# A change to a kernel

A Trainium2 kernel in Tile. Each change is traced through the code before it is run; then its result is given, and at the end why.

## The inputs

From the reference program:

~~~python
D_MODEL = 1024
BATCH = 1
SEQ = 512
DEPTH = 1
HEAD_DIM = 64
RWKV_HEADS = 8
ATTN_HEADS = 8
RWKV_WIDTH = RWKV_HEADS * HEAD_DIM
ATTN_WIDTH = ATTN_HEADS * HEAD_DIM
D_MIX = RWKV_WIDTH + ATTN_WIDTH
DECAY_RANK = 64
ICLR_RANK = 64
MOBA_BLOCK = 256
MOBA_TOPK = 3
Q_CHUNK = 32
RMS_EPS = 1e-6
GN_EPS = 64e-5
NEG = -1e30
N_RWKV_COLS = 3 * RWKV_WIDTH + DECAY_RANK + ICLR_RANK
N_ATTN_COLS = 3 * ATTN_WIDTH
D_IN_PROJ = N_RWKV_COLS + N_ATTN_COLS + D_MIX
RWKV_SPLITS = (RWKV_WIDTH, 2 * RWKV_WIDTH, 3 * RWKV_WIDTH, 3 * RWKV_WIDTH + DECAY_RANK)
kernel_name = "hymba_rwkv7_moba_alibi_sandwich"
_drawn_inputs = setup_inputs
def setup_inputs(seed: int = 0) -> dict:
    key = jax.random.key(seed)
    ks = jax.random.split(key, 16)
    L, D = DEPTH, D_MODEL
    nrm = jax.random.normal
    return {
        "x": nrm(ks[0], (BATCH, SEQ, D), jnp.float32),
        "g_pre": 1.0 + 0.05 * nrm(ks[1], (L, D), jnp.float32),
        "w_in": nrm(ks[2], (L, D, D_IN_PROJ), jnp.float32) * D ** -0.5,
        "tshift_mu": jax.random.uniform(ks[3], (L, N_RWKV_COLS), jnp.float32),
        "w0": jax.random.uniform(ks[4], (L, RWKV_WIDTH), jnp.float32, -6.0, 1.0),
        "w2": nrm(ks[5], (L, DECAY_RANK, RWKV_WIDTH), jnp.float32) * 0.5 * DECAY_RANK ** -0.5,
        "a0": 0.1 * nrm(ks[6], (L, RWKV_WIDTH), jnp.float32),
        "a2": nrm(ks[7], (L, ICLR_RANK, RWKV_WIDTH), jnp.float32) * 0.5 * ICLR_RANK ** -0.5,
        "k_k": 0.85 + 0.05 * nrm(ks[8], (L, RWKV_WIDTH), jnp.float32),
        "k_a": 1.0 + 0.05 * nrm(ks[9], (L, RWKV_WIDTH), jnp.float32),
        "r_k": 0.1 * nrm(ks[10], (L, RWKV_HEADS, HEAD_DIM), jnp.float32),
        "lnx_w": 1.0 + 0.05 * nrm(ks[11], (L, RWKV_WIDTH), jnp.float32),
        "lnx_b": 0.02 * nrm(ks[12], (L, RWKV_WIDTH), jnp.float32),
        "w_out": nrm(ks[13], (L, D_MIX, D), jnp.float32) * D_MIX ** -0.5,
        "g_post": 1.0 + 0.05 * nrm(ks[14], (L, D), jnp.float32),
    }
def setup_inputs(seed=0):
    import zlib
    import numpy as np
    out = dict(_drawn_inputs(seed))
    spreads = {}
    factors = {'w2': 3.408, 'lnx_b': 4.393}
    for name, (base, spread) in spreads.items():
        noise = np.random.default_rng([zlib.crc32(name.encode()), seed]).standard_normal(out[name].shape)
        drawn = base * np.exp(spread * noise) if base else spread * noise
        out[name] = __import__('jax').numpy.asarray(drawn.astype(out[name].dtype))
    for name, factor in factors.items():
        out[name] = (out[name] * factor).astype(out[name].dtype)
    return out
~~~

## The kernel

This version passes the check below. Lines that stand in the diff are not repeated here, as marked.

~~~python
import math
from contextlib import ExitStack
import concourse.bass as bass
import concourse.tile as tile
from concourse import mybir
from concourse.masks import make_identity
from concourse._compat import with_exitstack
F32 = mybir.dt.float32
F32R = mybir.dt.float32r
AF = mybir.ActivationFunctionType
ALU = mybir.AluOpType
AX = mybir.AxisListType
PSUM = bass.MemoryType.PSUM
DRAM = bass.MemoryType.DRAM
# ... lines 15 to 23 stand in the diff
GN_EPS = 64e-5
NEG = -1e30
HALF_DECAY = 0.5 * math.exp(-0.5)
MU, W0, A0, KK, KA, LNW, LNB, RK, GP = 0, 13, 17, 21, 25, 29, 33, 37, 41
NPRM = 49
@with_exitstack
def hybrid_layer(ctx, tc, x, g_pre, w_in, tshift_mu, w0, w2, a0, a2, k_k, k_a, r_k,
                 lnx_w, lnx_b, w_out, g_post, out):
    nc = tc.nc
# ... lines 33 to 70 stand in the diff
    bones = cst.tile([128, 128], F32, name="bones")
# ... lines 72 to 87 stand in the diff
    nc.vector.memset(eps[:, 0:1], RMS_EPS)
    nc.vector.memset(eps[:, 1:2], GN_EPS)
    dist = cst.tile([128, T], F32, name="dist")
    nc.gpsimd.iota(dist, pattern=[[1, T]], base=128 - T, channel_multiplier=-1,
                   allow_small_or_imprecise_dtypes=True)
# ... lines 93 to 99 stand in the diff
    nc.vector.tensor_scalar(omm, prm[:, MU:MU + 13], -1.0, 1.0, ALU.mult, ALU.add)
    hprm = cst.tile([128, 16], F32, name="hprm")
    nc.vector.tensor_scalar(hprm[:, 0:8], prm[:, W0:W0 + 8], 0.5, None, ALU.mult)
    nc.vector.tensor_scalar(hprm[:, 8:12], prm[:, KA:KA + 4], 0.5, None, ALU.mult)
# ... lines 104 to 140 stand in the diff
            for k in range(KT):
                nc.tensor.matmul(ps, w[:, k * 128:(k + 1) * 128], h[:, k, :], start=(n == 0), stop=(n == 23))
                n += 1
        return ps
    def shifted(c0, m, name):
        ps = proj(c0)
        t = t2(name)
# ... lines 148 to 160 stand in the diff
        thw = t2("thw")
        nc.scalar.activation(thw, ps, AF.Tanh, scale=0.5, bias=hprm[:, p:p + 1])
        ps = mps("ps_za")
        nc.tensor.matmul(ps, lora[64:128, 128 * p:128 * p + 128], wa[64:128, :], start=True, stop=True)
        tha = t2("tha")
# ... lines 166 to 390 stand in the diff
                nc.scalar.activation(PT[:, 0:n], ps[:, 0:n], AF.Copy)
            ps = mps("ps_o")
# ... lines 393 to 485 stand in the diff
def kernel(**inputs):
    import numpy as _np
    import concourse.bacc as _bacc
    import concourse.tile as _tile
    from concourse import mybir as _mybir
    from concourse.bass_utils import run_bass_kernel_spmd as _run
    nc = _bacc.Bacc("TRN2", target_bir_lowering=False, num_devices=1)
    arrays, args = {}, []
    for name in _INS:
        a = _np.ascontiguousarray(inputs[name])
        arrays[f"in_{name}_dram"] = a
        args.append(nc.dram_tensor(f"in_{name}_dram", a.shape, _mybir.dt.from_np(a.dtype), kind="ExternalInput").ap())
    for i, (shape, dtype) in enumerate(_OUTS):
        dt = _mybir.dt.from_np(_np.dtype(dtype))
        args.append(nc.dram_tensor(f"out_{i}_dram", shape, dt, kind="ExternalOutput").ap())
    with _tile.TileContext(nc) as tc:
        hybrid_layer(tc, *args)
    r = _run(nc, [arrays], core_ids=[0])
    got = tuple(r.results[0][f"out_{i}_dram"] for i in range(len(_OUTS)))
    return got[0]
~~~

## The check

Each version is built for the chip and then run in the instruction-level simulator with its race detector on. The run must end, and the outputs must be finite and agree with the reference within bounds. A version can fail by a data race, a semaphore race, a deadlock, NaN or inf, wrong values, a read of memory that it has not written, or a refusal by the build. The simulator fills memory that was never written with NaN and refuses most reads of bytes that still belong to an earlier tile. Tile gives a tile its slot at its first write; tiles of one tag take their slots in the order in which the code first writes them, while other ready work may be reordered; a deadlock over slots is found when the kernel is built.

## Change 1, to the kernel above

~~~diff
--- before.py
+++ after.py
@@ -15,9 +15,10 @@
 T = 512
 D = 1024
 HD = 64
-C = 32
+C = 64
 NCH = T // C
 NP = 4
+NH = 8
 KT = D // 128
 NB = T // 128
 RMS_EPS = 1e-6
@@ -33,38 +34,38 @@
     cst = ctx.enter_context(tc.tile_pool(name="cst", bufs=1))
     big = ctx.enter_context(tc.tile_pool(name="big", bufs=1))
     wp = ctx.enter_context(tc.tile_pool(name="wp", bufs=2))
-    tp = ctx.enter_context(tc.tile_pool(name="tp", bufs=12))
+    tp = ctx.enter_context(tc.tile_pool(name="tp", bufs=6))
     sm = ctx.enter_context(tc.tile_pool(name="sm", bufs=2))
-    dr = ctx.enter_context(tc.tile_pool(name="dr", bufs=2, space=DRAM))
+    dr = ctx.enter_context(tc.tile_pool(name="dr", bufs=1, space=DRAM))
     pp = ctx.enter_context(tc.tile_pool(name="pp", bufs=2, space=PSUM))
     pm = ctx.enter_context(tc.tile_pool(name="pm", bufs=3, space=PSUM))
     pc = ctx.enter_context(tc.tile_pool(name="pc", bufs=3, space=PSUM))
-    slots = {n: big.tile([128, 2048], F32, tag=n, name=n) for n in
-             ("AR0", "AR1", "Am0", "Am1", "BT0", "BT1", "BK", "UV", "V", "aq", "ak", "ya")}
+    names = ["Am0", "Am1", "Am2", "Am3", "AR0", "AR1", "BT0", "BT1", "UV0", "UV1", "BK", "BQ", "V", "qk"]
+    slots = {n: big.tile([128, 2048], F32, tag=n, name=n) for n in names}
     def slot(name, *dims):
         letters = "abcd"[:len(dims)]
         kw = dict(zip(letters, dims))
         return slots[name].rearrange(f"p ({' '.join(letters)}) -> p {' '.join(letters)}", **kw)
-    def t2(name, shape=(128, T), tag="t", bufs=7):
-        return tp.tile(list(shape), F32, tag=tag, name=name, bufs=bufs)
-    def mps(name, shape=(128, 512)):
-        return pm.tile(list(shape), F32, tag="m", name=name)
-    def cps(name, shape):
+    def reslot(name, *dims):
+        return big.tile([128, *dims], F32R, tag=name, name="r_" + name)
+    def t2(name, *dims):
+        return tp.tile([128, *(dims or (T,))], F32, tag="t", name=name)
+    def mps(name):
+        return pm.tile([128, 512], F32, tag="m", name=name)
+    def cps(name, *shape):
         return pc.tile(list(shape), F32, tag="c", name=name)
+    def small(name, *shape, bufs=2):
+        return sm.tile(list(shape), F32, name=name, tag=name, bufs=bufs)
     xt = x[0].rearrange("(b p) d -> p b d", p=128)
-    xsb = []
+    xsb = [slot(f"Am{b}", 2, D) for b in range(NB)]
     for b in range(NB):
-        xs = wp.tile([128, D], F32, tag="wraw", name="xs", bufs=2)
-        nc.sync.dma_start(xs, xt[:, b, :])
-        xsb.append(xs)
-    rows = cst.tile([NPRM, 128], F32, name="rows")
-    for src, at, n in ((tshift_mu, MU, 13), (w0, W0, 4), (a0, A0, 4), (k_k, KK, 4), (k_a, KA, 4),
-                       (lnx_w, LNW, 4), (lnx_b, LNB, 4), (g_pre, GP, 8)):
+        nc.sync.dma_start(xsb[b][:, 0, :], xt[:, b, :])
+    rows = t2("rows", 128)
+    for src, at, n in ((g_pre, GP, 8), (tshift_mu, MU, 13), (w0, W0, 4), (a0, A0, 4), (k_k, KK, 4),
+                       (k_a, KA, 4), (lnx_w, LNW, 4), (lnx_b, LNB, 4)):
         nc.sync.dma_start(rows[at:at + n, :], src[0].rearrange("(a p) -> a p", p=128))
     nc.sync.dma_start(rows[RK:RK + 4, :], r_k[0].rearrange("(a e) j -> a (e j)", e=2))
     lora = cst.tile([128, 512], F32, name="lora")
-    nc.sync.dma_start(lora[0:64, :], w2[0])
-    nc.sync.dma_start(lora[64:128, :], a2[0])
     win = w_in[0].rearrange("(k p) c -> p k c", p=128)
     ident = cst.tile([128, 128], F32, name="ident")
     make_identity(nc, ident)
@@ -72,16 +73,14 @@
     nc.vector.memset(bones, 0.0)
     nc.vector.memset(bones[0:64, 0:64], 1.0)
     nc.vector.memset(bones[64:128, 64:128], 1.0)
-    mask = cst.tile([128, 4, 32], F32, name="mask")
-    nc.vector.memset(mask, 0.0)
-    for g in range(4):
-        for half in range(2):
-            blk = mask[32 * g:32 * g + 32, 2 * half + (g % 2), :]
-            nc.vector.memset(blk, 1.0)
-            nc.gpsimd.affine_select(out=blk, in_=blk, pattern=[[1, 32]],
-                                    compare_op=ALU.is_gt if half == 0 else ALU.is_ge,
+    mask = cst.tile([128, 2, C], F32, name="mask")
+    nc.vector.memset(mask, 1.0)
+    for g in range(2):
+        for i, op in enumerate((ALU.is_gt, ALU.is_ge)):
+            blk = mask[64 * g:64 * g + 64, i, :]
+            nc.gpsimd.affine_select(out=blk, in_=blk, pattern=[[1, C]], compare_op=op,
                                     fill=0.0, base=0, channel_multiplier=-1)
-    keep = cst.tile([128, NCH, C], F32, name="keep")
+    keep = cst.tile([128, 2 * NCH, 32], F32, name="keep")
     nc.vector.memset(keep, 1.0)
     nc.vector.memset(keep[:, :, 0:1], 0.0)
     eps = cst.tile([128, 2], F32, name="eps")
@@ -93,7 +92,7 @@
     nc.gpsimd.affine_select(out=dist, in_=dist, pattern=[[-1, T]], compare_op=ALU.is_ge,
                             fill=256.0 * NEG, base=T - 128, channel_multiplier=1)
     ps = mps("ps_prm")
-    nc.tensor.transpose(ps[:, 0:NPRM], rows, ident[0:NPRM, 0:NPRM])
+    nc.tensor.transpose(ps[:, 0:NPRM], rows[0:NPRM, :], ident[0:NPRM, 0:NPRM])
     prm = cst.tile([128, NPRM], F32, name="prm")
     nc.vector.tensor_copy(prm, ps[:, 0:NPRM])
     omm = cst.tile([128, 13], F32, name="omm")
@@ -104,37 +103,28 @@
     nc.vector.tensor_scalar(hprm[:, 12:16], prm[:, KA:KA + 4], -0.5, 1.0, ALU.mult, ALU.add)
     def col(i):
         return prm[:, i:i + 1]
-    xhi = big.tile([128, KT, T], F32R, tag="xh", name="xhi", bufs=2)
-    xlo = big.tile([128, KT, T], F32R, tag="xh", name="xlo", bufs=2)
-    scaled = []
+    xhi = big.tile([128, KT, T], F32R, name="xhi")
+    xlo = big.tile([128, KT, T], F32R, name="xlo")
     for b in range(NB):
-        sq = slot(("AR0", "AR1")[b // 2], 2, D)[:, b % 2, :]
-        ss = sm.tile([128, 1], F32, name="ss", bufs=4)
-        nc.scalar.activation(sq, xsb[b], AF.Square, accum_out=ss)
-        rs = sm.tile([128, 1], F32, name="rs", bufs=4)
-        nc.scalar.activation(rs, ss, AF.Sqrt, scale=1.0 / D, bias=eps[:, 0:1])
-        rr = sm.tile([128, 1], F32, name="rr", bufs=4)
-        nc.vector.reciprocal(rr, rs)
-        xn = slot(("Am0", "Am1")[b // 2], 2, D)[:, b % 2, :]
-        nc.vector.tensor_scalar(xn, xsb[b], rr, None, ALU.mult)
-        scaled.append(xn)
+        ss = small("ss", 128, 1, bufs=4)
+        nc.scalar.activation(xsb[b][:, 1, :], xsb[b][:, 0, :], AF.Square, accum_out=ss)
+        nc.scalar.activation(ss, ss, AF.Sqrt, scale=1.0 / D, bias=eps[:, 0:1])
+        nc.vector.reciprocal(ss, ss)
+        nc.vector.tensor_scalar(xsb[b][:, 1, :], xsb[b][:, 0, :], ss, None, ALU.mult)
     for k in range(KT):
         ps = mps("ps_x")
         for b in range(NB):
-            nc.tensor.transpose(ps[:, b * 128:(b + 1) * 128], scaled[b][:, k * 128:(k + 1) * 128], ident)
+            nc.tensor.transpose(ps[:, b * 128:(b + 1) * 128], xsb[b][:, 1, k * 128:(k + 1) * 128], ident)
         nc.scalar.activation(xhi[:, k, :], ps, AF.Copy, scale=col(GP + k))
         nc.vector.scalar_tensor_tensor(xlo[:, k, :], ps, col(GP + k), xhi[:, k, :].bitcast(F32),
                                        ALU.mult, ALU.subtract)
-    def split_w(src):
-        raw = wp.tile([128, 1024], F32, tag="wraw", name="wraw", bufs=2)
-        nc.sync.dma_start(raw.rearrange("p (k c) -> p k c", k=src.shape[1]) if len(src.shape) == 3 else raw, src)
-        hi = wp.tile([128, 1024], F32R, tag="whi", name="whi", bufs=2)
-        lo = wp.tile([128, 1024], F32R, tag="wlo", name="wlo", bufs=2)
+    def proj(c0):
+        raw = wp.tile([128, 1024], F32, tag="wraw", name="wraw")
+        nc.sync.dma_start(raw.rearrange("p (k c) -> p k c", k=KT), win[:, :, c0:c0 + 128])
+        hi = wp.tile([128, 1024], F32R, tag="whi", name="whi")
+        lo = wp.tile([128, 1024], F32R, tag="wlo", name="wlo")
         nc.scalar.activation(hi, raw, AF.Copy)
         nc.gpsimd.tensor_sub(lo, raw, hi.bitcast(F32))
-        return hi, lo
-    def proj(c0):
-        hi, lo = split_w(win[:, :, c0:c0 + 128])
         ps = pp.tile([128, T], F32, tag="p", name="ps_proj")
         n = 0
         for w, h in ((hi, xhi), (hi, xlo), (lo, xhi)):
@@ -148,13 +138,16 @@
         nc.scalar.activation(t, ps, AF.Copy, scale=omm[:, m:m + 1])
         nc.vector.scalar_tensor_tensor(t[:, 1:T], ps[:, 0:T - 1], col(MU + m), t[:, 1:T], ALU.mult, ALU.add)
         return t
+    AR = [slot(f"AR{p // 2}", 2, NCH, 2, C)[:, p % 2] for p in range(NP)]
+    Am = [slot(f"Am{p}", 2, NCH, 2, C) for p in range(NP)]
+    BT = [slot(f"BT{p // 2}", 2, NCH, 128)[:, p % 2] for p in range(NP)]
+    UV = [slot(f"UV{c // 4}", 4, NH, HD)[:, c % 4] for c in range(NCH)]
+    dec = cst.tile([128, NP, NCH], F32, name="dec")
+    bonus = [cst.tile([128, T], F32, name=f"bonus{p}") for p in range(NP)]
     wa = cst.tile([128, T], F32, name="wa")
-    lo_t = shifted(1536, 12, "lora_t")
-    nc.scalar.activation(wa[0:64, :], lo_t[0:64, :], AF.Tanh)
-    nc.vector.tensor_copy(wa[64:128, :], lo_t[64:128, :])
-    bonus = [None] * NP
-    yfeat = [None] * NP
-    def rwkv_prep(p, UV, q):
+    def flat(m):
+        return m.rearrange("p a b -> p (a b)")
+    def rwkv_prep(p):
         k = shifted(512 + 128 * p, 4 + p, "k")
         ps = mps("ps_zw")
         nc.tensor.matmul(ps, lora[0:64, 128 * p:128 * p + 128], wa[0:64, :], start=True, stop=True)
@@ -166,225 +159,227 @@
         nc.scalar.activation(tha, ps, AF.Tanh, scale=0.5, bias=hprm[:, 4 + p:5 + p])
         nc.vector.tensor_scalar(thw, thw, -HALF_DECAY, -HALF_DECAY, ALU.mult, ALU.add)
         L = t2("L")
-        nc.vector.tensor_tensor_scan(L, keep.rearrange("p a b -> p (a b)"), thw, 0.0, ALU.mult, ALU.add)
-        E = sm.tile([128, NCH, C + 1], F32, name="E", bufs=1)
-        nc.gpsimd.memset(E[:, :, 0:1], 1.0)
-        Lv = L.rearrange("p (a b) -> p a b", b=C)
-        nc.scalar.activation(E[:, :, 1:C + 1], Lv, AF.Exp)
+        nc.vector.tensor_tensor_scan(L, flat(keep), thw, 0.0, ALU.mult, ALU.add)
+        L4 = L.rearrange("p (c h t) -> p c h t", h=2, t=32)
+        hl = small("hl", 128, NCH, 1)
+        nc.vector.tensor_copy(hl, L4[:, :, 0, 31:32])
+        nc.vector.tensor_tensor(L4[:, :, 0, :], L4[:, :, 0, :], hl.to_broadcast([128, NCH, 32]), ALU.subtract)
+        dl = small("dl", 128, NCH, 1)
+        nc.vector.tensor_add(dl[:, 0:NCH - 1], L4[:, 0:NCH - 1, 1, 31:32], hl[:, 1:NCH])
+        nc.scalar.activation(dec[:, p, 0:NCH - 1], dl[:, 0:NCH - 1, 0], AF.Exp)
+        E = small("E", 128, NCH, C + 1, bufs=1)
+        nc.scalar.activation(E[:, :, 0:1], hl, AF.Exp, scale=-1.0)
+        nc.scalar.activation(E[:, :, 1:C + 1], L.rearrange("p (c t) -> p c t", t=C), AF.Exp)
         en = t2("en")
         nc.scalar.activation(en, L, AF.Exp, scale=-1.0)
-        dec = sm.tile([128, NCH], F32, name="dec", bufs=4)
-        nc.vector.tensor_copy(dec.rearrange("p (a b) -> p a b", b=1), E[:, :, C:C + 1])
         sq = t2("ksq")
         nc.scalar.activation(sq, k, AF.Square, scale=col(KK + p))
         ps = mps("ps_ss")
         for b in range(NB):
             nc.tensor.matmul(ps[:, 2 * b:2 * b + 2], sq[:, 128 * b:128 * b + 128], bones[:, 0:128:64],
                              start=True, stop=True)
-        n2 = sm.tile([128, 2 * NB], F32, name="n2", bufs=2)
+        n2 = small("n2", 128, 2 * NB)
         nc.vector.tensor_scalar(n2, ps[:, 0:2 * NB], 1e-24, None, ALU.max)
-        n1 = sm.tile([128, 2 * NB], F32, name="n1", bufs=2)
-        nc.scalar.activation(n1, n2, AF.Sqrt)
-        rn = t2("rn", (128, 2 * NB, 64))
-        nc.vector.reciprocal(n2, n1)
-        nc.vector.tensor_copy(rn, n2.unsqueeze(2).to_broadcast([128, 2 * NB, 64]))
+        nc.scalar.activation(n2, n2, AF.Sqrt)
+        nc.vector.reciprocal(n2, n2)
+        rn = t2("rn", 2 * NB, HD)
+        nc.vector.tensor_copy(rn, n2.unsqueeze(2).to_broadcast([128, 2 * NB, HD]))
         ps = mps("ps_rn")
         for b in range(NB):
-            nc.tensor.transpose(ps[:, 128 * b:128 * b + 128],
-                                rn[:, 2 * b:2 * b + 2, :].rearrange("p a b -> p (a b)"), ident)
+            nc.tensor.transpose(ps[:, 128 * b:128 * b + 128], flat(rn[:, 2 * b:2 * b + 2, :]), ident)
         kkn = t2("kkn")
         nc.vector.scalar_tensor_tensor(kkn, k, col(KK + p), ps, ALU.mult, ALU.mult)
+        v3 = lambda t: t.rearrange("p (c t) -> p c t", t=C)
+        BK = slot("BK", 2, NCH, 2, C)[:, p % 2]
+        nc.vector.scalar_tensor_tensor(AR[p][:, :, 0, :], v3(kkn), -1.0, E[:, :, 0:C], ALU.mult, ALU.mult)
+        nc.vector.tensor_mul(kkn, kkn, en)
         g = t2("g")
         nc.vector.tensor_scalar(g, tha, hprm[:, 8 + p:9 + p], hprm[:, 12 + p:13 + p], ALU.mult, ALU.add)
-        kp = t2("kp")
-        nc.vector.tensor_mul(kp, k, g)
+        nc.vector.tensor_mul(k, k, g)
         nc.vector.tensor_scalar(tha, tha, 0.5, 0.5, ALU.mult, ALU.add)
-        kb = t2("kb")
-        nc.vector.tensor_mul(kb, kkn, en)
+        nc.vector.tensor_mul(BK[:, :, 0, :], v3(kkn), v3(tha))
+        nc.vector.tensor_mul(BK[:, :, 1, :], v3(k), v3(en))
         r = shifted(128 * p, p, "r")
-        AR = slot(f"AR{q}", NCH, 4, C)
-        BK = slot("BK", NCH, 4, C)
-        v4 = lambda t: t.rearrange("p (a b) -> p a b", b=C)
-        for e in range(2):
-            h = slice(64 * e, 64 * e + 64)
-            for M in (AR, BK):
-                nc.gpsimd.memset(M[h, :, 1 - e:4:2, :], 0.0)
-            nc.vector.tensor_mul(BK[h, :, e, :], v4(kb)[h], v4(tha)[h])
-            nc.vector.tensor_mul(BK[h, :, 2 + e, :], v4(kp)[h], v4(en)[h])
-            nc.vector.scalar_tensor_tensor(AR[h, :, e, :], v4(kkn)[h], -1.0, E[h, :, 0:C], ALU.mult, ALU.mult)
-            nc.vector.tensor_mul(AR[h, :, 2 + e, :], v4(r)[h], E[h, :, 1:C + 1])
-        rk = t2("rk")
-        nc.vector.scalar_tensor_tensor(rk, r, col(RK + p), kp, ALU.mult, ALU.mult)
-        Am = slot(f"Am{q}", NCH, 4, C)
-        BT = slot(f"BT{q}", NCH, 128)
-        for c0 in range(0, NCH, 4):
-            ps = mps("ps_A")
-            for c in range(4):
-                nc.tensor.matmul(ps[:, 128 * c:128 * c + 128], BK[:, c0 + c].rearrange("p a b -> p (a b)"),
-                                 AR[:, c0 + c].rearrange("p a b -> p (a b)"), start=True, stop=True)
-            nc.vector.tensor_mul(Am[:, c0:c0 + 4].rearrange("p c a b -> p c (a b)"),
-                                 ps.rearrange("p (c n) -> p c n", c=4),
-                                 mask.rearrange("p a b -> p (a b)").unsqueeze(1).to_broadcast([128, 4, 128]))
+        nc.vector.tensor_mul(AR[p][:, :, 1, :], v3(r), E[:, :, 1:C + 1])
+        nc.vector.scalar_tensor_tensor(r, r, col(RK + p), k, ALU.mult, ALU.mult)
+        msk = flat(mask).unsqueeze(1).to_broadcast([128, 4, 128])
+        for c0 in (0, 4):
+            for e in range(2):
+                h = slice(64 * e, 64 * e + 64)
+                ps = mps("ps_A")
+                for c in range(4):
+                    nc.tensor.matmul(ps[:, 128 * c:128 * c + 128], flat(BK[h, c0 + c]), flat(AR[p][h, c0 + c]),
+                                     start=True, stop=True)
+                nc.vector.tensor_mul(Am[p][:, e, c0:c0 + 4].rearrange("p c a b -> p c (a b)"),
+                                     ps.rearrange("p (c n) -> p c n", c=4), msk)
             ps = mps("ps_BT")
             for c in range(4):
-                nc.tensor.transpose(ps[:, 128 * c:128 * c + 128],
-                                    BK[:, c0 + c].rearrange("p a b -> p (a b)"), ident)
-            nc.scalar.activation(BT[:, c0:c0 + 4, :], ps.rearrange("p (c n) -> p c n", c=4), AF.Copy)
+                nc.tensor.transpose(ps[:, 128 * c:128 * c + 128], flat(BK[:, c0 + c]), ident)
+            nc.scalar.activation(BT[p][:, c0:c0 + 4, :], ps.rearrange("p (c n) -> p c n", c=4), AF.Copy)
+        for hf in range(2):
+            d = slice(32 * hf, 32 * hf + 32)
+            nc.sync.dma_start(bd[hf, p].rearrange("n s t -> s n t"),
+                              Am[p][d, :, :, 0, d].rearrange("s e c t -> s (e c) t"))
         v = shifted(1024 + 128 * p, 8 + p, "v")
         ps = mps("ps_bon")
-        nc.tensor.matmul(ps, bones, rk, start=True, stop=True)
-        bonus[p] = cst.tile([128, T], F32, name=f"bonus{p}")
+        nc.tensor.matmul(ps, bones, r, start=True, stop=True)
         nc.vector.tensor_mul(bonus[p], ps, v)
         ps = mps("ps_vt")
         for b in range(NB):
             nc.tensor.transpose(ps[:, 128 * b:128 * b + 128], v[:, 128 * b:128 * b + 128], ident)
         pv = ps.rearrange("p (b e i) -> p b e i", b=NB, e=2)
-        for s in range(4):
-            for e in range(2):
-                dst = UV[64 + 32 * e:96 + 32 * e, s:NCH:4, q, :]
-                src = pv[32 * s:32 * s + 32, :, e, :]
-                if e:
+        for g in range(2):
+            uv = slot(f"UV{g}", 4, NH, HD)
+            for s in range(2):
+                dst = uv[64:128, s:4:2, 2 * p:2 * p + 2, :]
+                src = pv[64 * s:64 * s + 64, 2 * g:2 * g + 2]
+                if s:
                     nc.vector.tensor_copy(dst, src)
                 else:
                     nc.scalar.activation(dst, src, AF.Copy)
-        return AR, Am, BT, dec
-    def rwkv_inverse(ops):
-        bd = dr.tile([2, 2, NCH, C, C], F32, name="bd", tag="bd")
-        qd = dr.tile([2, 2, NCH, C, C], F32, name="qd", tag="qd")
-        for q in range(2):
+    bd = dr.tile([2, NP, 2 * NCH, 32, 32], F32, name="bd")
+    qd = dr.tile([2, NP, 2 * NCH, 32, 32], F32, name="qd")
+    td = dr.tile([NP, 2 * NCH, 32, 32], F32, name="td")
+    def rwkv_inverse():
+        BQ = slot("BQ", 2, 32, 32)
+        B, Q = BQ[:, 0], BQ[:, 1]
+        nc.sync.dma_start(flat(B), bd.rearrange("h p n s t -> (h p n) (s t)"))
+        tm = sm.tile([128, 240], F32, name="tm", bufs=1)
+        nc.vector.tensor_copy(Q, B)
+        nc.vector.memset(flat(Q)[:, 0:1024:33], 1.0)
+        for u in range(1, 31):
+            w = 31 - u
+            t = tm[:, 0:u * w].rearrange("n (s t) -> n s t", t=w)
+            nc.vector.tensor_mul(t, Q[:, 0:u, u:u + 1].to_broadcast([128, u, w]),
+                                 B[:, u:u + 1, u + 1:32].to_broadcast([128, u, w]))
+            nc.vector.tensor_add(Q[:, 0:u, u + 1:32], Q[:, 0:u, u + 1:32], t)
+        nc.sync.dma_start(qd.rearrange("h p n s t -> (h p n) (s t)"), flat(Q))
+        nc.vector.tensor_copy(B[0:64], Q[0:64].rearrange("n s t -> n t s"))
+        nc.sync.dma_start(td.rearrange("p n s t -> (p n) (s t)"), flat(B[0:64]))
+        QX = slot("BK", 2 * NH * NCH // 2, 32)
+        nc.sync.dma_start(QX[0:32], td.rearrange("p n s t -> s (p n) t"))
+        for p in range(NP):
+            for hf in range(2):
+                d = slice(32 * hf, 32 * hf + 32)
+                nc.sync.dma_start(Am[p][d, :, :, 0, d].rearrange("s e c t -> s (e c) t"),
+                                  qd[hf, p].rearrange("n s t -> s n t"))
+        for p in range(NP):
+            ps = mps("ps_x1")
             for e in range(2):
-                nc.sync.dma_start(bd[q, e].rearrange("c s t -> s c t"), ops[q][1][32 * e:32 * e + 32, :, e, :])
-        BQ = slot("BK", 2, C, C)
-        B, Q = BQ[0:64, 0], BQ[0:64, 1]
-        nc.sync.dma_start(B.rearrange("n s t -> n (s t)"), bd.rearrange("q e c s t -> (q e c) (s t)"))
-        tm = sm.tile([64, 256], F32, name="tm", bufs=1)
-        nc.vector.tensor_copy(Q, B)
-        nc.vector.memset(Q.rearrange("n s t -> n (s t)")[:, 0:C * C:C + 1], 1.0)
-        for u in range(1, C - 1):
-            w = C - 1 - u
-            t = tm[:, 0:u * w].rearrange("n (s t) -> n s t", t=w)
-            nc.vector.tensor_mul(t, Q[:, 0:u, u:u + 1].to_broadcast([64, u, w]),
-                                 B[:, u:u + 1, u + 1:C].to_broadcast([64, u, w]))
-            nc.vector.tensor_add(Q[:, 0:u, u + 1:C], Q[:, 0:u, u + 1:C], t)
-        nc.sync.dma_start(qd.rearrange("q e c s t -> (q e c) (s t)"), Q.rearrange("n s t -> n (s t)"))
-        for q in range(2):
+                for c in range(NCH):
+                    n = e * NCH + c
+                    nc.tensor.matmul(ps[32:64, 32 * n:32 * n + 32], Am[p][0:32, e, c, 0, 32:64],
+                                     QX[0:32, 16 * p + n, :], start=True, stop=True)
+            nc.vector.tensor_copy(QX[32:64, 16 * p:16 * p + 16, :],
+                                  ps[32:64].rearrange("s (n t) -> s n t", t=32))
+            ps = mps("ps_x2")
             for e in range(2):
-                nc.sync.dma_start(ops[q][1][32 * e:32 * e + 32, :, e, :], qd[q, e].rearrange("c s t -> s c t"))
-    def rwkv_chain(ops, UV, yt):
-        P = None
-        f = lambda m: m.rearrange("p a b -> p (a b)")
-        yp = None
+                for c in range(NCH):
+                    n = e * NCH + c
+                    nc.tensor.matmul(ps[0:32, 32 * n:32 * n + 32], QX[32:64, 16 * p + n, :],
+                                     Am[p][32:64, e, c, 0, 32:64], start=True, stop=True)
+            nc.scalar.activation(Am[p][0:32, :, :, 0, 32:64].rearrange("s e c t -> s (e c) t"),
+                                 ps[0:32].rearrange("s (n t) -> s n t", t=32), AF.Copy)
+    yt = slot("BK", NB, NH, HD)
+    def rwkv_chain():
+        P = [None, None]
         for c in range(NCH):
-            rp = cps("rp", [64, 2, HD])
-            for q in range(2):
-                AR, Am, BT, dec = ops[q]
-                nc.tensor.matmul(rp[:, q, :], f(Am[64:128, c, 0:2, :]), UV[64:128, c, q, :], start=True, stop=(P is None))
-                if P is not None:
-                    nc.tensor.matmul(rp[:, q, :], f(AR[:, c, 0:2, :]), P[:, q, :], start=False, stop=True)
-            rs = sm.tile([64, 2, HD], F32, name="rsb", bufs=2)
-            nc.scalar.activation(rs, rp, AF.Copy)
-            up = cps("up", [64, 2, HD])
-            for q in range(2):
-                nc.tensor.matmul(up[:, q, :], f(ops[q][1][0:64, c, 0:2, :]), rs[:, q, :], start=True, stop=True)
-            nc.vector.tensor_copy(UV[0:64, c, :, :], up)
-            if c < NCH - 1:
-                dp = cps("dp", [128, 2, HD])
-                Pn = sm.tile([128, 2, HD], F32, name="Pst", bufs=3)
-                for q in range(2):
-                    AR, Am, BT, dec = ops[q]
-                    nc.tensor.matmul(dp[:, q, :], BT[:, c, :], UV[:, c, q, :], start=True, stop=True)
-                    if P is None:
-                        nc.vector.tensor_scalar(Pn[:, q, :], dp[:, q, :], dec[:, c:c + 1], None, ALU.mult)
+            uv = UV[c]
+            for g in range(2):
+                hs = slice(4 * g, 4 * g + 4)
+                heads = [(h, 4 * g + h, 2 * g + h // 2, h % 2) for h in range(4)]
+                P0 = P[g]
+                rp = cps("rp", 64, 4, HD)
+                for i, h, p, e in heads:
+                    nc.tensor.matmul(rp[:, i, :], Am[p][64:128, e, c, 0, :], uv[64:128, h, :],
+                                     start=True, stop=(c == 0))
+                    if c:
+                        j = slice(64 * e, 64 * e + 64)
+                        nc.tensor.matmul(rp[:, i, :], AR[p][j, c, 0, :], P0[j, i // 2, :], start=False, stop=True)
+                rs = small("rsb", 64, 4, HD, bufs=2)
+                nc.scalar.activation(rs, rp, AF.Copy)
+                up = cps("up", 64, 4, HD)
+                for i, h, p, e in heads:
+                    nc.tensor.matmul(up[:, i, :], Am[p][0:64, e, c, 0, :], rs[:, i, :], start=True, stop=True)
+                nc.vector.tensor_copy(uv[0:64, hs, :], up)
+                if c < NCH - 1:
+                    dp = cps("dp", 128, 2, HD)
+                    for i, h, p, e in heads:
+                        nc.tensor.matmul(dp[64 * e:64 * e + 64, i // 2, :], BT[p][:, c, 64 * e:64 * e + 64],
+                                         uv[:, h, :], start=True, stop=True)
+                    Pn = small(f"P{g}", 128, 2, HD, bufs=2)
+                    db = dec[:, 2 * g:2 * g + 2, c:c + 1].to_broadcast([128, 2, HD])
+                    if c:
+                        nc.vector.tensor_add(Pn, dp, P0)
+                        nc.vector.tensor_mul(Pn, Pn, db)
                     else:
-                        Pd = sm.tile([128, HD], F32, name="Pd", bufs=2)
-                        nc.gpsimd.tensor_scalar(Pd, P[:, q, :], dec[:, c:c + 1], None, ALU.mult)
-                        nc.vector.scalar_tensor_tensor(Pn[:, q, :], dp[:, q, :], dec[:, c:c + 1], Pd,
-                                                       ALU.mult, ALU.add)
-            yp = cps("yp", [64, 2, HD])
-            o = 64 * (c % 2)
-            for q in range(2):
-                AR, Am, BT, dec = ops[q]
-                nc.tensor.matmul(yp[:, q, :], f(Am[:, c, 2:4, :]), UV[:, c, q, :], start=True, stop=(P is None))
-                if P is not None:
-                    nc.tensor.matmul(yp[:, q, :], f(AR[:, c, 2:4, :]), P[:, q, :], start=False, stop=True)
-            nc.scalar.activation(yt[o:o + 64, c // 2], yp, AF.Copy)
-            P = Pn
-            yield
-    def rwkv_norm(half, yt):
-        G = NB * 2
-        for c0 in range(0, NCH // 2, 4):
-            y = yt[:, c0:c0 + 4].rearrange("p c q i -> p (c q) i")
-            s1 = sm.tile([128, G], F32, name="s1", bufs=2)
-            nc.vector.tensor_reduce(s1, y, AX.X, ALU.add)
-            nc.vector.tensor_scalar(s1, s1, 1.0 / HD, None, ALU.mult)
-            nc.vector.tensor_sub(y, y, s1.unsqueeze(2).to_broadcast([128, G, HD]))
-            sq = t2("gsq", (128, G, HD), tag="n", bufs=1)
-            nc.scalar.activation(sq, y, AF.Square)
-            s2 = sm.tile([128, G], F32, name="s2", bufs=2)
-            nc.vector.tensor_reduce(s2, sq, AX.X, ALU.add)
-            nc.scalar.activation(s2, s2, AF.Sqrt, scale=1.0 / HD, bias=eps[:, 1:2])
-            nc.vector.reciprocal(s2, s2)
-            nc.vector.tensor_mul(y, y, s2.unsqueeze(2).to_broadcast([128, G, HD]))
-            ps = mps("ps_y")
-            for c in range(4):
-                nc.tensor.transpose(ps[:, 128 * c:128 * c + 128],
-                                    yt[:, c0 + c].rearrange("p q i -> p (q i)"), ident)
-            pv = ps.rearrange("p (c e t) -> p c e t", e=2, t=C)
-            for q in range(2):
-                p = 2 * half + q
-                yn = t2("yn", tag="n", bufs=1)
-                cs = slice(64 * c0, 64 * c0 + 256)
-                for e in range(2):
-                    h = slice(64 * e, 64 * e + 64)
-                    nc.scalar.activation(yn[h, cs].rearrange("p (c t) -> p c t", t=C),
-                                         pv[64 * q:64 * q + 64, :, e, :], AF.Identity,
-                                         scale=prm[h, LNW + p:LNW + p + 1], bias=prm[h, LNB + p:LNB + p + 1])
-                nc.vector.tensor_add(bonus[p][:, cs], yn[:, cs], bonus[p][:, cs])
-                yfeat[p] = bonus[p]
-    aq, ak = [None] * NP, [None] * NP
-    yfa = [None] * NP
-    def attn_v():
-        V = slot("V", NB, 512)
-        for p in range(NP):
-            ps = proj(2688 + 128 * p)
-            t = t2("va")
-            nc.scalar.activation(t, ps, AF.Copy)
-            ps = mps("ps_va")
-            for b in range(NB):
-                nc.tensor.transpose(ps[:, 128 * b:128 * b + 128], t[:, 128 * b:128 * b + 128], ident)
-            nc.vector.tensor_copy(V[:, :, 128 * p:128 * p + 128], ps.rearrange("p (b n) -> p b n", b=NB))
-            yield
-        yield V
+                        nc.vector.tensor_mul(Pn, dp, db)
+                    P[g] = Pn
+                yp = cps("yp", 64, 4, HD)
+                for i, h, p, e in heads:
+                    nc.tensor.matmul(yp[:, i, :], Am[p][:, e, c, 1, :], uv[:, h, :], start=True, stop=(c == 0))
+                    if c:
+                        j = slice(64 * e, 64 * e + 64)
+                        nc.tensor.matmul(yp[:, i, :], AR[p][j, c, 1, :], P0[j, i // 2, :], start=False, stop=True)
+                nc.scalar.activation(yt[64 * (c % 2):64 * (c % 2) + 64, c // 2, hs, :], yp, AF.Copy)
+            if c % 2:
+                rwkv_norm(c // 2)
+    def rwkv_norm(b):
+        y = yt[:, b]
+        s1 = small("s1", 128, NH)
+        nc.vector.tensor_reduce(s1, y, AX.X, ALU.add)
+        nc.vector.tensor_scalar(s1, s1, 1.0 / HD, None, ALU.mult)
+        nc.vector.tensor_sub(y, y, s1.unsqueeze(2).to_broadcast([128, NH, HD]))
+        sq = t2("gsq", NH, HD)
+        nc.scalar.activation(sq, y, AF.Square)
+        s2 = small("s2", 128, NH)
+        nc.vector.tensor_reduce(s2, sq, AX.X, ALU.add)
+        nc.scalar.activation(s2, s2, AF.Sqrt, scale=1.0 / HD, bias=eps[:, 1:2])
+        nc.vector.reciprocal(s2, s2)
+        nc.vector.tensor_mul(y, y, s2.unsqueeze(2).to_broadcast([128, NH, HD]))
+    def rwkv_out(p):
+        ps = mps("ps_y")
+        for b in range(NB):
+            nc.tensor.transpose(ps[:, 128 * b:128 * b + 128], flat(yt[:, b, 2 * p:2 * p + 2, :]), ident)
+        yn = t2("yn")
+        nc.scalar.activation(yn, ps, AF.Identity, scale=col(LNW + p), bias=col(LNB + p))
+        nc.vector.tensor_add(bonus[p], yn, bonus[p])
+    V = slot("V", NB, 512)
+    qk = slot("qk", 2, 2, T)
+    ya = slot("BQ", NB, 512)
+    def attn_v(p):
+        ps = proj(2688 + 128 * p)
+        t = t2("va")
+        nc.scalar.activation(t, ps, AF.Copy)
+        ps = mps("ps_va")
+        for b in range(NB):
+            nc.tensor.transpose(ps[:, 128 * b:128 * b + 128], t[:, 128 * b:128 * b + 128], ident)
+        nc.vector.tensor_copy(V[:, :, 128 * p:128 * p + 128], ps.rearrange("p (b n) -> p b n", b=NB))
     def attn_qk(p):
         ps = proj(1664 + 128 * p)
-        aq[p] = qkb[0][:, p, :]
-        nc.scalar.activation(aq[p], ps, AF.Copy, scale=0.125)
-        yield
+        nc.scalar.activation(qk[:, p % 2, 0, :], ps, AF.Copy, scale=0.125)
         ps = proj(2176 + 128 * p)
-        ak[p] = qkb[1][:, p, :]
-        nc.vector.tensor_copy(ak[p], ps)
-        yield
-    def attn_head(h, V, ya):
+        nc.vector.tensor_copy(qk[:, p % 2, 1, :], ps)
+    def attn_head(h):
         p, e = h // 2, h % 2
         rg = slice(64 * e, 64 * e + 64)
-        bias = sm.tile([128, T], F32, name="bias", bufs=1)
+        q, k = qk[rg, p % 2, 0, :], qk[rg, p % 2, 1, :]
+        bias = t2("bias")
         nc.vector.tensor_scalar(bias, dist, 2.0 ** -(h + 1), None, ALU.mult)
         for b in range(NB):
             n = (b + 1) * 128
             ps = mps("ps_s")
-            nc.tensor.matmul(ps[:, 0:n], aq[p][rg, 128 * b:128 * b + 128], ak[p][rg, 0:n], start=True, stop=True)
-            S = t2("S", tag="s", bufs=4)
-            m = sm.tile([128, 1], F32, name="mx", bufs=4)
-            nc.vector.tensor_tensor_reduce(S[:, 0:n], ps[:, 0:n], bias[:, T - n:T], 1.0, -3.0e38,
-                                           ALU.add, ALU.max, m)
-            nc.vector.tensor_scalar(m, m, -1.0, None, ALU.mult)
-            su = sm.tile([128, 1], F32, name="su", bufs=4)
-            nc.scalar.activation(S[:, 0:n], S[:, 0:n], AF.Exp, bias=m, accum_out=su)
-            nc.vector.reciprocal(su, su)
+            nc.tensor.matmul(ps[:, 0:n], q[:, 128 * b:128 * b + 128], k[:, 0:n], start=True, stop=True)
+            S = t2("S")
+            m = small("mx", 128, 2, bufs=4)
+            nc.vector.tensor_tensor_reduce(S[:, 0:n], ps[:, 0:n], bias[:, T - n:T], -1.0, 3.0e38,
+                                           ALU.add, ALU.min, m[:, 0:1])
+            nc.scalar.activation(S[:, 0:n], S[:, 0:n], AF.Exp, scale=-1.0, bias=m[:, 0:1], accum_out=m[:, 1:2])
+            nc.vector.reciprocal(m[:, 1:2], m[:, 1:2])
             ps = mps("ps_pt")
             for j in range(b + 1):
                 nc.tensor.transpose(ps[:, 128 * j:128 * j + 128], S[:, 128 * j:128 * j + 128], ident)
-            PT = t2("PT", tag="s", bufs=4)
+            PT = t2("PT")
             if b % 2:
                 nc.vector.tensor_copy(PT[:, 0:n], ps[:, 0:n])
             else:
@@ -393,93 +388,92 @@
             for j in range(b + 1):
                 nc.tensor.matmul(ps[:, 0:HD], PT[:, 128 * j:128 * j + 128], V[:, j, 64 * h:64 * h + 64],
                                  start=(j == 0), stop=(j == b))
-            nc.vector.tensor_scalar(ya[:, b, 64 * h:64 * h + 64], ps[:, 0:HD], su, None, ALU.mult)
-            yield
-    gate = [None] * (2 * NP)
+            nc.vector.tensor_scalar(ya[:, b, 64 * h:64 * h + 64], ps[:, 0:HD], m[:, 1:2], None, ALU.mult)
+    def gate(i):
+        return slot(f"AR{i // 4}", 4, T)[:, i % 4]
     def gates(i):
         ps = proj(3200 + 128 * i)
         t = t2("gt")
         nc.scalar.activation(t, ps, AF.Tanh, scale=0.5)
-        gate[i] = gt[i // 4][:, i % 4, :]
-        nc.vector.scalar_tensor_tensor(gate[i], t, 1.0, ps, ALU.add, ALU.mult)
-    def run(gen):
-        for _ in gen:
-            pass
-    def half_prep(half):
-        UV = slot("UV", NCH, 2, HD)
-        ops = [rwkv_prep(2 * half + q, UV, q) for q in range(2)]
-        rwkv_inverse(ops)
-        return ops, UV
-    def half_chain(half, ops, UV, fill):
-        yt = wp.tile([128, NCH // 2, 2, HD], F32, tag="yt", name="yt", bufs=1)
-        for c, _ in enumerate(rwkv_chain(ops, UV, yt)):
-            for f in fill.get(c, []):
-                f()
-        rwkv_norm(half, yt)
-    h0 = half_prep(0)
-    gv = attn_v()
-    for _ in range(NP):
-        next(gv)
-    V = next(gv)
-    qkb = [slot("aq", NP, T), slot("ak", NP, T)]
-    for p in range(NP):
-        run(attn_qk(p))
-    half_chain(0, *h0, {})
-    h1 = half_prep(1)
-    gt = [slot("BK", 4, T), slot("aq", 4, T)]
-    ya = slot("ya", NB, 512)
-    for h in range(2 * NP):
-        run(attn_head(h, V, ya))
-    for i in range(2 * NP):
-        gates(i)
-    half_chain(1, *h1, {})
-    yhi = big.tile([128, KT, T], F32R, tag="xh", name="yhi", bufs=2)
-    ylo = big.tile([128, KT, T], F32R, tag="xh", name="ylo", bufs=2)
+        nc.vector.scalar_tensor_tensor(gate(i), t, 1.0, ps, ALU.add, ALU.mult)
+    yhi, ylo = [None] * 2, [None] * 2
     def gated(i, src):
         y = t2("yg")
-        nc.vector.scalar_tensor_tensor(y, src, 0.5, gate[i], ALU.mult, ALU.mult)
-        nc.scalar.activation(yhi[:, i, :], y, AF.Copy)
-        nc.gpsimd.tensor_sub(ylo[:, i, :], y, yhi[:, i, :].bitcast(F32))
-    for p in range(NP):
-        ps = mps("ps_ya")
-        for b in range(NB):
-            nc.tensor.transpose(ps[:, 128 * b:128 * b + 128], ya[:, b, 128 * p:128 * p + 128], ident)
-        gated(NP + p, ps)
-    for p in range(NP):
-        gated(p, yfeat[p])
-    who = [big.tile([128, 2, 1024], F32R, tag=n, name="who") for n in ("AR0", "AR1", "V", "BT0")]
-    wlo = [big.tile([128, 2, 1024], F32R, tag=n, name="wlo") for n in ("Am0", "Am1", "ak", "BT1")]
-    for k in range(KT):
-        raw = wp.tile([128, 1024], F32, tag="wraw", name="wor", bufs=2)
+        nc.vector.scalar_tensor_tensor(y, src, 0.5, gate(i), ALU.mult, ALU.mult)
+        nc.scalar.activation(yhi[i // 4][:, i % 4, :], y, AF.Copy)
+        nc.vector.tensor_sub(ylo[i // 4][:, i % 4, :], y, yhi[i // 4][:, i % 4, :].bitcast(F32))
+    who, wlo = [None] * 4, [None] * 4
+    def wout(k):
+        raw = wp.tile([128, 1024], F32, tag="wraw", name="wor")
         nc.sync.dma_start(raw, w_out[0, 128 * k:128 * k + 128, :])
+        if who[k // 2] is None:
+            who[k // 2] = reslot(f"Am{k // 2}", 2, 1024)
+            wlo[k // 2] = reslot(("BT0", "BT1", "UV0", "UV1")[k // 2], 2, 1024)
         hi, lo = who[k // 2][:, k % 2, :], wlo[k // 2][:, k % 2, :]
         nc.scalar.activation(hi, raw, AF.Copy)
         nc.gpsimd.tensor_sub(lo, raw, hi.bitcast(F32))
-    gpb = wp.tile([128, D], F32, tag="yt", name="gpb", bufs=1)
+    nc.sync.dma_start(lora[0:64, :], w2[0])
+    nc.sync.dma_start(lora[64:128, :], a2[0])
+    lt = shifted(1536, 12, "lora_t")
+    nc.scalar.activation(wa[0:64, :], lt[0:64, :], AF.Tanh)
+    nc.vector.tensor_copy(wa[64:128, :], lt[64:128, :])
+    for p in range(NP):
+        rwkv_prep(p)
+    rwkv_inverse()
+    for p in range(NP):
+        attn_v(p)
+    for p in range(2):
+        attn_qk(p)
+    rwkv_chain()
+    for h in range(4):
+        attn_head(h)
+    for p in range(2, NP):
+        attn_qk(p)
+    for p in range(NP):
+        rwkv_out(p)
+    for h in range(4, NH):
+        attn_head(h)
+    order = [4, 5, 6, 7, 0, 1, 2, 3]
+    for i in order:
+        gates(i)
+        wout(i)
+    gpb = wp.tile([128, D], F32, tag="wraw", name="gpb")
     nc.sync.dma_start(gpb, g_post.to_broadcast([128, D]))
-    order = [4, 5, 6, 7, 0, 1, 2, 3]
+    yhi[1], ylo[1] = reslot("V", 4, T), reslot("qk", 4, T)
+    for p in range(NP):
+        ps = mps("ps_ya")
+        for b in range(NB):
+            nc.tensor.transpose(ps[:, 128 * b:128 * b + 128], ya[:, b, 128 * p:128 * p + 128], ident)
+        gated(NP + p, ps)
+    yhi[0], ylo[0] = reslot("BK", 4, T), reslot("BQ", 4, T)
+    for p in range(NP):
+        gated(p, bonus[p])
     for b in range(NB):
-        xs = wp.tile([128, D], F32, tag="whi", name="xres", bufs=2)
+        xs = wp.tile([128, D], F32, tag="whi", name="xres")
         nc.sync.dma_start(xs, xt[:, b, :])
-        o = wp.tile([128, 2, 512], F32, tag="wlo", name="o", bufs=2)
-        st = sm.tile([128, 3], F32, name="st", bufs=2)
+        o = wp.tile([128, 2, 512], F32, tag="wlo", name="o")
+        st = small("st", 128, 3)
         for n in range(2):
-            ps = pp.tile([128, 512], F32, tag="p", name="ps_out")
+            if n:
+                ps = mps("ps_out")
+            else:
+                ps = pp.tile([128, 512], F32, tag="p", name="ps_out")
             i = 0
-            for y, ws in ((yhi, who), (ylo, who), (yhi, wlo)):
-                for k in order:
-                    nc.tensor.matmul(ps, y[:, k, 128 * b:128 * b + 128],
-                                     ws[k // 2][:, k % 2, 512 * n:512 * n + 512], start=(i == 0), stop=(i == 23))
-                    i += 1
+            for g in (1, 0):
+                for y, ws in ((yhi, who), (ylo, who), (yhi, wlo)):
+                    for k in range(4 * g, 4 * g + 4):
+                        nc.tensor.matmul(ps, y[g][:, k % 4, 128 * b:128 * b + 128],
+                                         ws[k // 2][:, k % 2, 512 * n:512 * n + 512],
+                                         start=(i == 0), stop=(i == 23))
+                        i += 1
             sq = t2("osq")
             nc.scalar.activation(sq, ps, AF.Square, accum_out=st[:, n:n + 1])
             nc.vector.tensor_mul(o[:, n, :], ps, gpb[:, 512 * n:512 * n + 512])
         nc.vector.tensor_add(st[:, 2:3], st[:, 0:1], st[:, 1:2])
         nc.scalar.activation(st[:, 2:3], st[:, 2:3], AF.Sqrt, scale=1.0 / D, bias=eps[:, 0:1])
         nc.vector.reciprocal(st[:, 2:3], st[:, 2:3])
-        nc.vector.scalar_tensor_tensor(o.rearrange("p a b -> p (a b)"), o.rearrange("p a b -> p (a b)"),
-                                       st[:, 2:3], xs, ALU.mult, ALU.add)
-        nc.sync.dma_start(out[0, 128 * b:128 * b + 128, :], o.rearrange("p a b -> p (a b)"))
+        nc.vector.scalar_tensor_tensor(flat(o), flat(o), st[:, 2:3], xs, ALU.mult, ALU.add)
+        nc.sync.dma_start(out[0, 128 * b:128 * b + 128, :], flat(o))
 _INS = ['x', 'g_pre', 'w_in', 'tshift_mu', 'w0', 'w2', 'a0', 'a2', 'k_k', 'k_a', 'r_k', 'lnx_w', 'lnx_b',
         'w_out', 'g_post']
 _OUTS = [((1, 512, 1024), 'float32')]
~~~

### Trace

1. Hunks in order.
- Constants: C 32→64, so NCH=8; NH=8.
- Pools: tp tag "t" bufs 6; dr bufs 1; 14 big slots of 8 KiB; `reslot`, `small`; x loads into Am0-3; `rows` becomes a "t" tile; mask [128,2,64]; keep [128,16,32].
- Norm in place in Am slots; xhi, xlo get their own tags; `split_w` inlined into `proj`.
- `rwkv_prep`: L centred per chunk, `dec`, E, in-place k/kkn/r, per-head ps_A, DMA to `bd`, UV fill.
- `rwkv_inverse`: 32×32 inverses, `td`, QX in BK, ps_x1/ps_x2.
- Chain over 8 heads; norm; `rwkv_out`; attention with min-reduce; gates into AR; reslots; output loop.

2. SBUF bytes per partition.
- big: 14×8192 + 2×16384 = 147456.
- wp: 3 tags×2×4096 = 24576. tp: 6×2048 = 12288.
- cst: lora 2048, ident 512, bones 512, mask 512, keep 2048, eps 32, dist 2048, prm 224, omm 64, hprm 64, dec 128, bonus 8192, wa 2048 = 18432.
- sm: ss 128, hl 64, dl 64, E 2080, n2 64, tm 960, rsb 2048, P0 1024, P1 1024, s1 64, s2 64, mx 128, st 64 = 7776.
- Total 210528. The Trainium skill page "SBUF — State Buffer" gives 224−16 = about 208 KiB = 212992. It fits by about 2,300 bytes. PSUM stays at 2+3+3 = 8 banks.

3. Can tag "t" deadlock with six slots in `rwkv_prep`? First writes and live sets:
- k, thw, tha: 3. L: 4; thw's last read is the scan, so 3 remain.
- en: k, tha, L, en. L's readers (hl, subtract, dl, two Exps into E, en) come before it or are it; L frees.
- sq frees after ps_ss; rn after ps_rn; kkn: k, tha, en, kkn.
- g: 5, frees after `tensor_mul(k, k, g)`. The BK writes free kkn, tha, en.
- r: k, r. v: r, v. The peak is 5.
`rows` frees at its transpose, `lt` after the writes to wa. Attention holds bias, S, PT. E (bufs 1) is last read into AR[p], before the next prep writes it. Six slots suffice.

4. Pool pc, three slots. rp frees on the copy to rs, up on the copy into uv, dp on Pn, yp on yt; none waits on a later tile. P{g} with bufs 2: Pn of chunk c+1 needs the slot of chunk c−1's Pn, last read by yp of chunk c, which is earlier in code.

5. Reslots. `who` takes Am after the chain; `wlo` takes BT/UV after the chain; V and qk after the heads. BK is taken after `rwkv_out`. `ylo[0]` takes BQ, first written in `gated(0)`, after the `ya` transposes. gpb holds one wraw slot to the end and no later wraw tile exists. `gate(i)` overwrites AR after the chain. These are ordered.

6. Unwritten reads. `bd` is defined below `rwkv_prep` but before its first call. `dl` and `dec` column 7 are unwritten; `db` is formed only for `c < NCH - 1`. uv[0:64] is written by `tensor_copy(uv[0:64, hs, :], up)` before dp and yp read `uv[:, h, :]`; rp reads only 64:128. QX is [64,32]: rows 0:32 come from td, rows 32:64 from ps_x1. tm: max u·w = 15·16 = 240, equal to its width.

7. Arithmetic. The scan resets every 32 tokens; subtracting hl from half 0 makes L relative to mid-chunk; E[0] = exp(−hl) is the chunk start. State P is held at mid-chunk reference minus the intra-chunk part: dec = exp(L4[c,1,31] + hl[c+1]), and Pn = (dp+P0)·dec matches. Exponents span 32 steps of at most 0.61, so exp(19.4) is finite. The inverse's off-diagonal block is Q11·B12·Q22. x1 has lhsT B12[s,t'], rhs QX[s,n] = Q11[n,s], giving (Q11B12)ᵀ[t',n]. x2 has lhsT that, rhs Q22[t',t], giving [n,t]. bd row order (h p n) puts hf=0 in B[0:64], and 16p+n indexes it. UV chunk 4g+2b'+s matches block 2g+b', half s. In attention, S = −(ps+bias) with m its min, and Exp(−S+m) is the stable softmax if the 4th argument scales the output; the Trainium skill does not say.

8. PSUM groups in rp, c≥1: per head, `start=True` then `start=False` at once. A later start clears bits only of finished groups. dp: each matmul is start/stop, disjoint columns or partitions. The written-bits are sound.

9. Do two row tiles write one bank unordered? The Trainium skill page "PSUM — Partial Sum Buffer" states that different row tiles cannot access one bank together and that software must synchronise them; TensorE instructions get only queue order under Tile.
- ps_A: a new `mps` tile per e, all four matmuls on rows h. Safe.
- ps_x1: all rows 0:32; ps_x2: all rows 32:64. Safe.
- ps_zw and ps_za: separate tiles.
- rp, c=0: all four matmuls use `Am[p][64:128, ...]`, row tile 64, one tile. Safe.
- rp, c=1, g=0, head i=0 (e=0): the first matmul has lhsT `Am[p][64:128, e, c, 0, :]` and rhs `uv[64:128, h, :]`, K=64 at row 64. The second has `AR[p][j, c, 0, :]` and `P0[j, i // 2, :]` with j = 0:64, K=64 at row 0. Both write `rp[:, 0, :]`, partitions 0:64, the same columns. These are two 64-row tiles of one tiling mode, on disjoint array rows, into one bank and quadrant, back to back.
The previous code paired the row-64 matmul with `AR[:, c, 0:2, :]` at K=128, which overlaps its rows; the zero-padded layout that allowed this is removed. The next matmul, head 1's at row 64, follows the row-0 one into the same bank with no wait either. No printed line puts a semaphore between them. This recurs for every even head, c = 1..7.

10. yp, c≥1: a K=128 matmul stands between each pair of K=64 matmuls (rows 0, then 64), and overlaps both; less exposed. up: all row 0, dp: K=128 with column tiles 0 and 64, which may share a bank.

11. Legality elsewhere. `tensor_add(Pn, dp, P0)` has one PSUM input. Matmul outputs start at 0, 32 or 64. The DMA `(e c)` merge in Am has strides 1024 and 8×128, so it merges. GpSimd touches SBUF only. The Copy with a column scale was present before.

12. Weighing. Space fits narrowly, slots do not deadlock, the algebra checks out and no unwritten read turned up. The certain finding is step 9: row tile 64 and row tile 0 write the rp bank unsynchronised from chunk 1 on. The forecast is a PSUM bank conflict flagged as a race. Less likely are a builder refusal of that pattern or of space, or a pass if the detector treats TensorE queue order as sufficient.

Verdict before the run: it fails with a data race (chance of passing: 22 in 100).

### Result

The version failed with a data race.

~~~text
PsumBankConflict: PSUM bank conflict (core 0): PE WRITE(rp_1643) and the earlier PE WRITE(rp_1643) both use PSUM bank 6, partitions 0-31, and nothing orders them: the earlier instruction is PE instruction #896 and engine PE is only synchronized with PE instructions through #881. PSUM collision: two Tensor Engine matmuls from different row tiles (stationary operands at SBUF partitions 64 and 0, tiling mode 64x64) write the same PSUM bank quadrant (partitions 0-63 and 0-63) without ordering. The PE array runs different row tiles of one tiling mode concurrently; on trn2 this is NRT error 1004 (PSUM_COLLISION) at 4 or more fp32 columns per matmul and silently wrong sums at 1-2 columns.
Prior Instruction I-1644 :  PE Matmult out=[dt.float32@rp_1643_set:[[256, 64], [1, 64]]] in=[dt.float32@UV0_89_set+131584:[[2048, 64], [1, 64]], dt.float32@Am0_81_set+131200:[[2048, 64], [1, 64]]] start_tensor_calc=True stop_tensor_calc=False tile_size=(64, 64) tile_position=(64, 0) 
Current Instruction I-1645 :  PE Matmult out=[dt.float32@rp_1643_set:[[256, 64], [1, 64]]] in=[dt.float32@P0_1609_set:[[128, 64], [1, 64]], dt.float32@AR0_85_set+128:[[2048, 64], [1, 64]]] start_tensor_calc=False stop_tensor_calc=True tile_size=(64, 64) tile_position=(0, 0) 
~~~

## Trying a fix

Step 9 found this fault: I-1644, row tile 64 (`Am`, `UV0`), and I-1645, row tile 0 (`AR`, `P0`), both write `rp_1643`, bank 6, unordered. Zero-padding the state, head by head, makes the `AR` products K=128 again; `yp`, with the same half-row operands, is mended alike.

~~~diff
--- before.py
+++ after.py
@@ -143,5 +143,6 @@
     BT = [slot(f"BT{p // 2}", 2, NCH, 128)[:, p % 2] for p in range(NP)]
     UV = [slot(f"UV{c // 4}", 4, NH, HD)[:, c % 4] for c in range(NCH)]
-    dec = cst.tile([128, NP, NCH], F32, name="dec")
+    dec = cst.tile([128, NH, NCH], F32, name="dec")
+    nc.vector.memset(dec, 0.0)
     bonus = [cst.tile([128, T], F32, name=f"bonus{p}") for p in range(NP)]
     wa = cst.tile([128, T], F32, name="wa")
@@ -167,5 +168,7 @@
         dl = small("dl", 128, NCH, 1)
         nc.vector.tensor_add(dl[:, 0:NCH - 1], L4[:, 0:NCH - 1, 1, 31:32], hl[:, 1:NCH])
-        nc.scalar.activation(dec[:, p, 0:NCH - 1], dl[:, 0:NCH - 1, 0], AF.Exp)
+        for e in range(2):
+            h = slice(64 * e, 64 * e + 64)
+            nc.scalar.activation(dec[h, 2 * p + e, 0:NCH - 1], dl[h, 0:NCH - 1, 0], AF.Exp)
         E = small("E", 128, NCH, C + 1, bufs=1)
         nc.scalar.activation(E[:, :, 0:1], hl, AF.Exp, scale=-1.0)
@@ -245,5 +248,5 @@
         B, Q = BQ[:, 0], BQ[:, 1]
         nc.sync.dma_start(flat(B), bd.rearrange("h p n s t -> (h p n) (s t)"))
-        tm = sm.tile([128, 240], F32, name="tm", bufs=1)
+        tm = t2("tm", 240)
         nc.vector.tensor_copy(Q, B)
         nc.vector.memset(flat(Q)[:, 0:1024:33], 1.0)
@@ -295,6 +298,5 @@
                                      start=True, stop=(c == 0))
                     if c:
-                        j = slice(64 * e, 64 * e + 64)
-                        nc.tensor.matmul(rp[:, i, :], AR[p][j, c, 0, :], P0[j, i // 2, :], start=False, stop=True)
+                        nc.tensor.matmul(rp[:, i, :], AR[p][:, c, 0, :], P0[:, i, :], start=False, stop=True)
                 rs = small("rsb", 64, 4, HD, bufs=2)
                 nc.scalar.activation(rs, rp, AF.Copy)
@@ -304,10 +306,9 @@
                 nc.vector.tensor_copy(uv[0:64, hs, :], up)
                 if c < NCH - 1:
-                    dp = cps("dp", 128, 2, HD)
+                    dp = cps("dp", 128, 4, HD)
                     for i, h, p, e in heads:
-                        nc.tensor.matmul(dp[64 * e:64 * e + 64, i // 2, :], BT[p][:, c, 64 * e:64 * e + 64],
-                                         uv[:, h, :], start=True, stop=True)
-                    Pn = small(f"P{g}", 128, 2, HD, bufs=2)
-                    db = dec[:, 2 * g:2 * g + 2, c:c + 1].to_broadcast([128, 2, HD])
+                        nc.tensor.matmul(dp[:, i, :], BT[p][:, c, :], uv[:, h, :], start=True, stop=True)
+                    Pn = small(f"P{g}", 128, 4, HD, bufs=2)
+                    db = dec[:, 4 * g:4 * g + 4, c:c + 1].to_broadcast([128, 4, HD])
                     if c:
                         nc.vector.tensor_add(Pn, dp, P0)
@@ -320,6 +321,5 @@
                     nc.tensor.matmul(yp[:, i, :], Am[p][:, e, c, 1, :], uv[:, h, :], start=True, stop=(c == 0))
                     if c:
-                        j = slice(64 * e, 64 * e + 64)
-                        nc.tensor.matmul(yp[:, i, :], AR[p][j, c, 1, :], P0[j, i // 2, :], start=False, stop=True)
+                        nc.tensor.matmul(yp[:, i, :], AR[p][:, c, 1, :], P0[:, i, :], start=False, stop=True)
                 nc.scalar.activation(yt[64 * (c % 2):64 * (c % 2) + 64, c // 2, hs, :], yp, AF.Copy)
             if c % 2:
~~~

The zeros in `dec` clear each head's foreign half of `Pn`, so full-height `AR` adds only zero terms. `rp` mixes row tile 64 with K=128, as the passing kernel did; `yp` is all K=128. The wider `P0`, `P1` and `dec` add 2176 bytes; moving `tm` to tag "t" returns 960, giving 211744 of about 208 KiB. Attention's reduce and numerical bounds, untested after the early stop, are the main risk. Chance of passing: 80 in 100.

The patched version passed the check.

The passing run shows the bank conflict gone and raises no second fault. The patched version was not run on a chip. The patch cures the fault: in `rp` and `yp` each `AR` product now spans all 128 rows, which adds no wait and keeps the chunk of 64. It gives up the half-height state products, and `dp` computes cross-head halves that `dec` zeroes. The move of `tm` was not tested alone, so it is not proven necessary.

## Why change 1 failed

By the rule that step 9 names, software must keep different row tiles off one PSUM bank at the same time. Queue order does not do that. Before the change, `AR[:, c, 0:2, :]` spanned all 128 rows of a zero-padded layout, so no second row tile arose. A chip would be harmed: the message gives error 1004 at 4 or more fp32 columns per matmul, and each of these writes 64.

The trace in hindsight. The forecast was right, and step 9 decided it. Step 2 holds: its sums recount, and the build accepted the space and the slots. Step 3 wrongly counts two Exps into `E` among the readers of `L`: the one into `E[:, :, 0:1]` reads `hl`. Its slot count does not change. Step 7 left open the meaning of the fourth `tensor_tensor_reduce` argument; the patched version keeps that line and passes. Step 10's doubt about `yp` was not reached by the failing run, and the patched version rewrites the `AR` matmuls there.

To carry over. When a change replaces full 128-row operands with 32- or 64-row slices, list the start partition of the stationary operand of each matmul writing one PSUM bank. Two different starts in one tiling mode into the same bank and quadrant can collide unless something beyond queue order separates them, even within one accumulation group.
